# A change to a kernel

A Trainium2 kernel in raw Bass. Each change is traced through the code before it is run; then its result is given, and at the end why.

## The inputs

From the reference program:

~~~python
D_MODEL = 1024
BATCH = 1
SEQ = 1024
DEPTH = 2
DEC_BATCH = 1
DEC_SEQ = 256
PAST_LEN = 128
N_EVEN = (DEPTH + 1) // 2
N_ODD = DEPTH // 2
D_FF = 4 * D_MODEL
EPS = 1e-6
GDN_HEADS = 4
GDN_DK = 128
GDN_DV = 128
GDN_CONV = 5
GDN_CHUNK = 64
GDN_W = GDN_HEADS * GDN_DV
GDN_COLS = 4 * GDN_W + 4 * GDN_HEADS
RWKV_HEADS = 8
RWKV_N = 64
RWKV_W = RWKV_HEADS * RWKV_N
RWKV_DECAY_LORA = 64
RWKV_AAA_LORA = 64
RWKV_GATE_LORA = 128
RWKV_LN_EPS = 64e-5
RWKV_COLS = 3 * RWKV_W + 2 * RWKV_DECAY_LORA + 2 * RWKV_AAA_LORA + RWKV_GATE_LORA
P_EVEN = GDN_COLS + RWKV_COLS
MLA_HEADS = 8
MLA_Q_LORA = 256
MLA_KV_LORA = 128
MLA_NOPE = 128
MLA_ROPE = 64
MLA_V = 128
ROPE_BASE = 10000.0
Q_BLOCK = 128
P_ODD = MLA_Q_LORA + MLA_KV_LORA + MLA_ROPE
kernel_name = 'hybrid_gdn_rwkv7_mla_encoder'
~~~

The reference program's inputs, by name, type and shape:

~~~text
x_prompt: float32 [1, 1024, 1024]
x_sample: float32 [1, 256, 1024]
norm_mix_pre: float32 [2, 1024]
norm_mix_post: float32 [2, 1024]
norm_ffn_pre: float32 [2, 1024]
norm_ffn_post: float32 [2, 1024]
w_ff1: float32 [2, 1024, 4096]
w_ff2: float32 [2, 4096, 1024]
w_in_even: float32 [1, 1024, 3984]
w_out_even: float32 [1, 1024, 1024]
gdn_conv: float32 [1, 5, 1536]
gdn_A_log: float32 [1, 2, 4]
gdn_dt_bias: float32 [1, 2, 4]
gdn_o_norm: float32 [1, 128]
rwkv_mu: float32 [1, 2, 1920]
rwkv_w0: float32 [1, 2, 512]
rwkv_w2: float32 [1, 2, 64, 512]
rwkv_a0: float32 [1, 2, 512]
rwkv_a2: float32 [1, 2, 64, 512]
rwkv_g2: float32 [1, 128, 512]
rwkv_k_k: float32 [1, 512]
rwkv_k_a: float32 [1, 512]
rwkv_r_k: float32 [1, 8, 64]
rwkv_ln_g: float32 [1, 512]
rwkv_ln_b: float32 [1, 512]
w_in_odd: float32 [1, 1024, 448]
mla_q_norm: float32 [1, 256]
mla_w_q_b: float32 [1, 256, 1536]
mla_kv_norm: float32 [1, 128]
mla_w_kv_b: float32 [1, 128, 2048]
w_out_odd: float32 [1, 1024, 1024]
~~~

## The kernel

This version passes the check below. Parts that the changes do not touch are left out, as marked.

~~~python
import math
from contextlib import ExitStack
import numpy as np
import concourse.bass as bass
from concourse import mybir
F32 = mybir.dt.float32
F32R = mybir.dt.float32r
I32 = mybir.dt.int32
ACT = mybir.ActivationFunctionType
ALU = mybir.AluOpType
AX = mybir.AxisListType
P = 128
D = 1024
KB = D // P
T_PROMPT, T_SAMPLE = 1024, 256
NT = T_PROMPT + T_SAMPLE
# ... lines 17 to 22 left out
RH, RN = 8, 64
# ... lines 24 to 35 left out
LEVELS = 7
# ... lines 37 to 41 left out
def bcm(ap, m):
    return ap.unsqueeze(1).broadcast_to([ap.shape[0], m, ap.shape[1]])
class Chain:
    def __init__(self, eng, sem, i=None, per=0, before=0):
        self.eng, self.sem, self.i, self.per, self.before, self.n = eng, sem, i, per, before, 0
# ... lines 47 to 52 left out
class Env:
    def __init__(self, nc, stack, tag):
        self.nc, self.stack, self.tag, self.made = nc, stack, tag, []
    def sb(self, name, shape, dtype=F32):
        return self.stack.enter_context(self.nc.sbuf_tensor(f"{self.tag}_{name}", shape, dtype))
    def pair(self, name, shape):
        return [self.sb(f"{name}_{part}", shape, F32R) for part in ("high", "low")]
    def banks(self, n):
        return [self.stack.enter_context(self.nc.psum_tensor(f"{self.tag}_bank{i}", [P, 512], F32)) for i in range(n)]
# ... lines 62 to 68 left out
    pe.matmul(out, stationary[0], moving[0], start=start, stop=False)
    pe.matmul(out, stationary[0], moving[1], start=False, stop=False)
    return pe.matmul(out, stationary[1], moving[0], start=False, stop=stop)
def both(pair, *index):
    return tuple(part[index] for part in pair)
def residual_norm(nc, E, x_src, x_dst, hT, ident, gain_rows, X, g_post, g_pre, up=None, columns=None, rows_stored=None):
# ... lines 75 to 86 left out
    ps = [E.stack.enter_context(nc.psum_tensor(f"{E.tag}_ps{j}", [P, KB, P], F32)) for j in range(2)]
    (gains, eps_set, mix_squares, mix_root, mix_inverse, mix_scaled, x_updated, x_squares, x_root, x_inverse, h_ready,
     turned, high_done, low_done) = (
        E.sem(n) for n in ("gains", "eps_set", "mix_squares", "mix_root", "mix_inverse", "mix_scaled", "x_updated",
                           "x_squares", "x_root", "x_inverse", "h_ready", "turned", "high_done", "low_done"))
# ... lines 92 to 249 left out
        at = base + 3 * PADDED
# ... lines 251 to 279 left out
def in_projections(nc, E, hT, columns, gates, conv_w, mu, o_norm_w, conv_dst, shift_dst, z_dst, ins, after):
    CONV, SHIFT = CONV_BLOCKS // 3, RWKV_BLOCKS // 3
    TURNS = CONV + SHIFT
    LAST = TURNS - 1
    n_ab = 4 * GH
    H = (GW + n_ab) // 2
# ... lines 286 to 297 left out
    bank = E.banks(8)
# ... lines 299 to 302 left out
        E.sem(n) for n in ("multiplied", "copied", "taps_done", "silu_done", "conv_chain", "shift_chain",
                           "zeroed", "taps_loaded", "setup_chain"))
    z_loaded, o_norm_loaded, z_w_high, z_w_low, z_product, z_silu, z_done, ab_done = (
        E.sem(n) for n in ("z_loaded", "o_norm_loaded", "z_w_high", "z_w_low", "z_product", "z_silu", "z_done", "ab_done"))
# ... lines 307 to 508 left out
def feed_forward(nc, E, rows, ident, hT, acc, up, gain_rows, g_post, x_src, x_dst, stored_later=None):
    GB = 2
    GROUPS = D_FF // (GB * P)
    NQ = len(PIECES)
# ... lines 513 to 521 left out
    bank = [ups[j // 2][:, j % 2, :] for j in range(4)]
# ... lines 523 to 529 left out
        E.sem(n) for n in ("w1_high", "w1_low", "w2_high", "w2_low", "up_product", "relu_done",
                           "squared", "f_high", "f_low", "down_product", "added"))
# ... lines 532 to 534 left out
        E.sem(n) for n in ("gain_done", "eps_set", "mix_squares", "mix_root", "mix_inverse", "mix_scaled", "x_updated"))
    x_stored = stored_later or E.sem("x_stored")
    LAST = GROUPS - 1
    UP = GB * NQ
    DOWN = TILES * 2
    UNITS = [(q, b) for q in range(NQ) for b in range(GB)]
    BEFORE_FIRST = 4
    TURNS = ((4, 5), (6, 7), (8, 9))
# ... lines 543 to 552 left out
    with nc.Block() as block:
# ... lines 554 to 625 left out
        def _(act):
            def row(t):
# ... lines 628 to 685 left out
        def _(dve):
            def row(t):
# ... lines 688 to 737 left out
def prepare_tokens(nc, E, ins, ident, eps, gates, rates, conv_fm, shift_fm, fm_both, fm_dir, tm_both, tm_dir, first):
# ... lines 739 to 750 left out
        two(n, [P, RB, P]) for n in ("kk_raw", "k_a_part", "k_rest", "r_weighed", "rksum"))
# ... lines 752 to 758 left out
    bank = E.banks(8)
# ... lines 760 to 775 left out
    def blocks(ap):
# ... lines 777 to 781 left out
    with nc.Block() as block:
        @block.sync
        def _(sp):
            def load_rk(n):
                cols = slice(n * P, (n + 1) * P)
                sp.dma_start(rk[n % 2][:, :, :], shift_fm.rearrange("b p n -> p b n")[:, :, cols]).then_inc(rk_loaded[n % 2], 16)
            def load_qkv(n):
                cols = slice(n * P, (n + 1) * P)
# ... lines 790 to 962 left out
                act.activation(rates["G"][d][:, :, :], by_tile(bank[W_BANK[d]][:, 0:N_TH]), ACT.Copy).then_inc(s["rate_act_chain"], 1)
# ... lines 964 to 1087 left out
def mix_scopes(nc, phase, dram, ins, acc, gates, ident, conv_fm, shift_fm, stop, first):
# ... lines 1089 to 1092 left out
    with ExitStack() as own:
        def sb(name, shape):
            return own.enter_context(nc.sbuf_tensor(name, shape, F32))
# ... lines 1096 to 1102 left out
def recurrences(nc, E, ins, ident, rates, shift_fm, fm_both, fm_dir, tm_both, tm_dir, out):
    G, GR = 6, 4
    direction = [0, 1, 0, 0, 1, 1]
    width = [P, P, RN, RN, RN, RN]
    Q = 3
    quad = [0, 0, 1, 2, 1, 2]
    slot = [1 - d for d in direction]
    AHEAD = 3
# ... lines 1111 to 1122 stand in the diff
    A_ov = [None, None] + [E.sb(f"A_ov{g}", [P, GR, P]) for g in range(2, G)]
    fb = [E.sb(f"fb{d}", [P, 3, GH, P]) for d in range(2)]
# ... lines 1125 to 1131 left out
    S_r = [E.sb(f"S_r{d}", [P, RB, 2, RN]) for d in range(2)]
# ... lines 1133 to 1135 left out
    e_neg = [E.sb(f"e_neg{d}", [P, RB, EDGES]) for d in range(2)]
    KD = [E.sb(f"KD{d}", [P, GH, P]) for d in range(2)]
    grow, decay = E.sb("grow", [P, GH, P]), [E.sb(f"decay{d}", [P, GH, P]) for d in range(2)]
# ... lines 1139 to 1151 stand in the diff
    sums = [E.sb(f"sums{d}", [P, EDGES]) for d in range(2)]
    keep = [E.sb(f"keep{d}", [P, TILES]) for d in range(2)]
    ones = E.sb("ones", [P, P])
    ps = E.stack.enter_context(nc.psum_tensor(f"{E.tag}_ps", [P, 8, 512], F32))
# ... lines 1156 to 1172 stand in the diff
    ar_in = [E.sem(f"ar_in{d}") for d in range(2)]
# ... lines 1174 to 1176 left out
    def nth(per, i, o, k):
        return per * i + (per * o + k)
# ... lines 1179 to 1182 left out
    def heads(ap, n=P):
        return ap.rearrange("p (h n) -> p h n", n=n)
# ... lines 1185 to 1190 left out
    def pair_slots(b, pair):
        return ps[:, b, 0:4 * RN].rearrange("p (a b n) -> p b a n", a=2, n=RN)[:, pair, :, :]
    def rate(name, d, t):
        return bc(rates[name][d][:, bass.ds(t, 1), :].rearrange("p o h -> p (o h)"), P)
    def unit(u):
        m, q = divmod(u, RQ)
# ... lines 1197 to 1224 stand in the diff
        @block.sync
# ... lines 1226 to 1279 left out
        def _(pe):
# ... lines 1281 to 1292 left out
            def w_sums(i, o, d):
                pe.wait_ge(dir_in[d], nth(32, i, o, 32))
                for k in range(RB):
# ... lines 1296 to 1332 stand in the diff
                    pe.wait_ge(s["g_inner_out"], nth(LAST - 1, i, o, m))
                else:
# ... lines 1335 to 1348 stand in the diff
                for k in range(RB):
                    last = pe.transpose(ps[:, 0, k * P:(k + 1) * P], src[d][:, k, :], ident[:, :])
                last.then_inc(s["turned"], 1)
            def pairs(b, src, made, d, half):
# ... lines 1353 to 1358 left out
                last.then_inc(s[made], 1)
            def b_pairs(i, n):
# ... lines 1361 to 1363 left out
                else:
                    pe.wait_ge(s["b_masked"], 4 * i + n - 1)
                    pe.wait_ge(s["b_pairs_used"], 4 * i + n - 1)
# ... lines 1367 to 1390 stand in the diff
                    pe.wait_ge(s["inner_out"], X_UNITS * i + u + 1)
                pe.wait_ge(s["y_out"], UNITS * i + u + 1)
# ... lines 1393 to 1409 stand in the diff
                pe.wait_ge(s["k_pairs_used"], 4 * i + 1)
                for d in range(2):
                    for h in range(GR):
                        last = pe.matmul(ps[:, 4 + d, h * P:(h + 1) * P], fb[d][:, 0, h, :], S_g[d][:, h, :],
                                         start=True, stop=True)
# ... lines 1415 to 1420 stand in the diff
                last.then_inc(s["g_solved"], 1)
            def g_outs(i, d):
                pe.wait_ge(s["g_u"], 2 * i + d + 1)
                if d == 0:
                    pe.wait_ge(s["k_pairs_used"], 4 * i + 2)
                    pe.wait_ge(s["kdec"], 2 * i + 2)
# ... lines 1427 to 1474 left out
            def one_turn(i, more):
# ... lines 1476 to 1535 left out
                if more:
                    g_first(i, 1)
# ... lines 1538 to 1540 left out
                    pe.wait_ge(v_in[d], 16 * i + 16)
# ... lines 1542 to 1547 stand in the diff
                    gy(i, 1, 0)
# ... lines 1549 to 1590 left out
        def _(act):
# ... lines 1592 to 1594 left out
            def w_exp(i, o, d):
                act.wait_ge(s["w_sums"], nth(2, i, o, d + 1))
                act.activation(by_bank(e_pos[d]), edges_view(4 + 2 * d), ACT.Exp).then_inc(s["act_chain"], 1)
                act.wait_ge(s["act_chain"], nth(2, i, o, d + 1))
                act.activation(by_bank(e_neg[d]), edges_view(4 + 2 * d), ACT.Exp, scale=-1.0).then_inc(s["w_exp"], 1)
            def x_ones(q):
                act.activation(fixed_columns(Xp[q], 0), ident_columns(), ACT.Copy).then_inc(s["ones_set"], 1)
            def xt_ones():
                for q in range(1, Q):
                    act.activation(fixed_columns(XTp[q], 1), ident_columns(), ACT.Copy).then_inc(s["ones_set"], 1)
# ... lines 1605 to 1649 stand in the diff
            def u_copy(i, g):
                act.wait_ge(s["solved"], 4 * i + g - 1)
                act.activation(U[g], heads(ps[:, g + 2, 0:4 * RN], RN), ACT.Copy).then_inc(s["u"], 1)
            def one_turn(i, more):
                turned(i, 1, 0, 1)
                g_inner(i, 0, 4)
                g_y(i, 0, 4)
# ... lines 1657 to 1662 stand in the diff
                x_first(i, 2)
                y_copy(i, 0)
                xt_first(i, 2)
                for u in range(UNITS):
                    if 0 < u < X_UNITS:
# ... lines 1668 to 1673 stand in the diff
                        act.wait_ge(s["g_state"], 2 * i + 2)
                        g_ones()
                if more:
                    g_xt_first(i, 1)
# ... lines 1678 to 1689 left out
                if more:
# ... lines 1691 to 1700 left out
                    x_ones(2)
# ... lines 1702 to 1707 stand in the diff
                x_ones(q)
# ... lines 1709 to 1718 left out
            for i in range(TILES):
# ... lines 1720 to 1725 stand in the diff
            pool.memset(out[:, DVE_TILES:TILES, :], 0.0).then_inc(s["cleared"], 1)
            pool.wait_ge(s["sum_consts"], SUM_CONSTS)
            def g_rows(i, o, d):
# ... lines 1729 to 1767 stand in the diff
                first(i, 2)
                for u in range(1, 4):
                    mask(i, u)
                if more:
                    g_rows(i, 1, 0)
                for u in range(4, 9):
                    mask(i, u)
# ... lines 1775 to 1781 stand in the diff
                    for v in range(AHEAD + 1):
                        g_mask(i, 1, v)
# ... lines 1784 to 1786 left out
            for d in range(2):
                last_tile = TILES_P - 1 if d == 0 else TILES_P
                for name in ("exp_rest", "exp_last"):
# ... lines 1790 to 1797 stand in the diff
                g_mask(0, 0, v)
            for i in range(TILES):
                one_turn(i, i + 1 < TILES)
            pool.wait_ge(s["zt_product"], UNITS * TILES)
# ... lines 1802 to 1807 stand in the diff
                dve.wait_ge(s["g_sums"], nth(2, i, o, d + 1))
                link(dve.tensor_tensor(decay[d][:, :, :], heads(ps[:, 4 + d, :]), rate("G", d, t), ALU.subtract))
                dve.tensor_tensor(decay[d][:, :, :], decay[d][:, :, :], bcm(outside[d][:, :], GH),
                                  ALU.add).then_inc(s["g_shift"], 1)
            def gram(link, i, o, d):
                t = tile(d, i, o)
                dve.wait_ge(s["g_decay"], nth(2, i, o, d + 1))
                dve.wait_ge(s["gram"], nth(2, i, o, d + 1))
                v = pairs_view(6 - 2 * d)
                for h in range(GH):
                    link(dve.scalar_tensor_tensor((NTc[0][:, h, :], gY[:, h, :])[d], v[:, h, 0, :],
                                                  rates["neg_beta"][d][:, bass.ds(t, 1), h], decay[d][:, h, :],
# ... lines 1820 to 1839 stand in the diff
                dve.tensor_tensor(BT[d], BT[d], e_neg[d][:, :, inc_cols[d]], ALU.mult).then_inc(s["b_rows"], 1)
# ... lines 1841 to 1858 left out
            def k_masks(link, i, n):
# ... lines 1860 to 1864 left out
                dve.tensor_tensor(A_ov[g][:, :, :], v[:, :, 1, :], bcm(incl[d][:, :], GR), ALU.mult).then_inc(s["k_pairs_used"], 1)
            def rests(i, d):
                dve.scalar_tensor_tensor(rest[d][:, :, :], bc(e_pos[d][:, :, end_col[d]], 2), keep[d][:, bass.ds(i, 1)],
                                         bcm(head_cols[:, :], RB), ALU.mult, ALU.mult).then_inc(s["rest_made"], 1)
            def joins(link, i, u):
                m, q = unit(u)
# ... lines 1871 to 1883 stand in the diff
                dve.tensor_tensor(R[d], heads(tb[d][:, 1, :]), R[d], ALU.subtract).then_inc(s["g_right_out"], 1)
            def g_u(i, d):
                dve.wait_ge(s["g_solved"], 2 * i + d + 1)
                dve.tensor_tensor(U[d], heads(ps[:, 4 + d, :]), rate("beta", d, tile(d, i)), ALU.mult).then_inc(s["g_u"], 1)
# ... lines 1888 to 1986 left out
def gate_and_project(nc, E, ins, ident, mix, z_tm, tm_both, w_out, x_src, x_dst, g_post, g_pre, up):
# ... lines 1988 to 2007 left out
    ps = [E.stack.enter_context(nc.psum_tensor(f"{E.tag}_ps{j}", [P, 2, 512], F32)) for j in range(4)]
    gains, mix_squares, mix_root, mix_inverse, mix_scaled, x_updated, x_squares, x_root, x_inverse, h_ready = (
        E.sem(n) for n in ("gains", "mix_squares", "mix_root", "mix_inverse", "mix_scaled", "x_updated",
                           "x_squares", "x_root", "x_inverse", "h_ready"))
# ... lines 2012 to 2014 left out
        E.sem(n) for n in ("eps_set", "centred", "squared", "summed", "rooted", "inverse", "dve_chain",
                           "act_chain", "pool_chain", "used_g", "used_r"))
    w_high, w_low, turned, high_done, low_done, multiplied = (
        E.sem(n) for n in ("w_high", "w_low", "turned", "high_done", "low_done", "multiplied"))
# ... lines 2019 to 2032 left out
    with nc.Block() as block:
# ... lines 2034 to 2145 left out
        def _(pool):
# ... lines 2147 to 2153 left out
            def add(t):
# ... lines 2155 to 2165 left out
        def _(dve):
# ... lines 2167 to 2201 left out
            def rows(t):
# ... lines 2203 to 2235 left out
def latents(nc, E, ins, hT, spare, ql, kvl, kvlT, krA, krB, tables, row_scale, raw_weights):
# ... lines 2237 to 2253 left out
    bank = E.banks(8)
# ... lines 2255 to 2258 left out
        E.sem(n) for n in ("ones_loaded", "tables_loaded", "gains_loaded", "weights_loaded", "eps_set", "w_high", "w_low",
                           "swap_high", "swap_low", "multiplied", "squared", "q_high", "q_low", "raw_out", "sums", "rooted",
                           "row_rooted", "row_inverse", "row_done", "inverse", "normal", "kv_high", "kv_low", "terms",
                           "turned", "kr_high", "kr_done", "zeroed"))
    NQ = len(PIECES)
# ... lines 2264 to 2271 left out
    with nc.Block() as block:
# ... lines 2273 to 2287 left out
        def _(pe):
            def blocks(q):
# ... lines 2290 to 2320 left out
        def _(act):
# ... lines 2322 to 2347 left out
            for u in range(2):
                to, source = swapped(u)
# ... lines 2350 to 2442 left out
def attend(nc, E, ins, ident, ql, kvl, kvlT, krA, krB, tables, row_scale, raw_weights, out):
    NQ = len(PIECES)
# ... lines 2445 to 2447 left out
    GROUPS = ALL // GROUP
# ... lines 2449 to 2460 left out
    ps = E.stack.enter_context(nc.psum_tensor(f"{E.tag}_ps", [P, 8, 512], F32))
# ... lines 2462 to 2465 left out
        E.sem(n) for n in ("rows_turned", "rows_high", "rows_low", "w_flipped", "w_flipped_out", "wa_product", "wa_high",
                           "wa_low", "wrope_high", "wrope_low", "qa_product", "qa_high", "qa_low", "qr_product", "qr_terms",
                           "qr_turned", "qr_high", "qr_low"))
    scored, largest, shifted, exped, inverse, scaled, turned, high_done, low_done, weighted, written = (
        E.sem(n) for n in ("scored", "largest", "shifted", "exped", "inverse", "scaled", "turned", "high_done", "low_done",
                           "weighted", "written"))
# ... lines 2472 to 2487 left out
        at = n % GROUP
# ... lines 2489 to 2494 left out
    with nc.Block() as block:
# ... lines 2496 to 2502 left out
        def _(pe):
# ... lines 2504 to 2572 left out
            def turn(n):
# ... lines 2574 to 2578 left out
                to = turned_keys(n)
# ... lines 2580 to 2582 left out
            def weigh(i, part):
                k0, nk = keys(GROUP * i)
                blocks = nk // P
# ... lines 2586 to 2800 left out
def latent_tensors(nc, stack, spare):
    def pair(name, shape):
        return [stack.enter_context(nc.sbuf_tensor(f"{name}_{part}", shape, F32R)) for part in ("high", "low")]
    def one(name, shape, dtype=F32):
        return stack.enter_context(nc.sbuf_tensor(name, shape, dtype))
# ... lines 2806 to 2810 left out
def project_latent(nc, E, ins, ident, mix, w_out, x, g_post, g_pre, up):
# ... lines 2812 to 2822 left out
    ps = [E.stack.enter_context(nc.psum_tensor(f"{E.tag}_ps{j}", [P, 2, 512], F32)) for j in range(4)]
# ... lines 2824 to 2827 left out
        E.sem(n) for n in ("wv_loaded", "flipped", "flipped_out", "w_product", "w_high", "w_low", "high_done", "low_done",
                           "multiplied"))
    gains, eps_set, mix_squares, mix_root, mix_inverse, mix_scaled, x_updated, x_squares, x_root, x_inverse, h_ready = (
        E.sem(n) for n in ("gains", "eps_set", "mix_squares", "mix_root", "mix_inverse", "mix_scaled", "x_updated",
                           "x_squares", "x_root", "x_inverse", "h_ready"))
# ... lines 2833 to 2838 left out
    with nc.Block() as block:
# ... lines 2840 to 2929 left out
        def _(dve):
# ... lines 2931 to 2939 left out
            def rows(t):
# ... lines 2941 to 2967 left out
def program(nc, ins, outs, stop=99):
# ... lines 2969 to 2972 left out
    with ExitStack() as whole:
        def scope(tag):
            stack = ExitStack()
# ... lines 2976 to 2979 left out
        top.stack = whole
        acc = top.sb("acc", [P, TILES, D])
        gates = top.sb("gates", [P, TILES, 4 * GH])
        ident = top.sb("ident", [P, P])
# ... lines 2984 to 2999 left out
        def phase(tag, f, *args, **kw):
            stack, E = scope(tag)
# ... lines 3002 to 3009 left out
        def pair(stack, name):
            return [stack.enter_context(nc.sbuf_tensor(f"{name}_{part}", [P, KB, NT], F32R)) for part in ("high", "low")]
        first = FirstTokens(top, acc)
# ... lines 3013 to 3054 left out
def constants():
    s = np.arange(P)[:, None]
    t = np.arange(P)[None, :]
    mid = P // 2
# ... lines 3059 to 3063 left out
    c["c_head_cols"] = (s // RN == np.arange(2)[None, :]) * 1.0
    incl = np.stack([s <= t, s >= t]) * 1.0
    excl = np.stack([s < t, s > t]) * 1.0
    c["c_incl"], c["c_excl"] = incl, excl
    c["c_outside"] = (incl - 1.0) * 1e9
# ... lines 3069 to 3080 stand in the diff
    c["c_keep"] = keep
    inv = 1.0 / (np.float32(10000.0) ** (np.arange(0, ROPE, 2, dtype=np.float32) / np.float32(ROPE)))
    at = np.concatenate([np.arange(T_PROMPT), np.arange(T_SAMPLE)]).astype(np.float32)
    ang = (inv.astype(np.float32)[:, None] * at[None, :]).astype(np.float32)
    c["c_cos"] = np.concatenate([np.cos(ang), np.cos(ang)], 0)
# ... lines 3086 to 3101 left out
~~~

## The check

Each version is built for the chip and then run in the instruction-level simulator with its race detector on. The run must end, and the outputs must be finite and agree with the reference within bounds. A version can fail by a data race, a semaphore race, a deadlock, NaN or inf, wrong values, a read of memory that it has not written, or a refusal by the build. The simulator fills memory that was never written with NaN and refuses most reads of bytes that still belong to an earlier tile.

## Change 1, to the kernel above

~~~diff
--- before.py
+++ after.py
@@ -1111,12 +1111,16 @@
     LAST = LEVELS - 1
     EDGES = P + 1
     NTc = [E.sb(f"NT{q}", [P, GR, P]) for q in range(Q)]
-    Xp = [E.sb(f"X{q}", [P, 2, GR, P]) for q in range(Q)]
-    XTp = [E.sb(f"XT{q}", [P, 2, GR, P]) for q in range(Q)]
-    X = [Xp[quad[g]][:, slot[g], :, :] for g in range(G)]
-    XT = [XTp[quad[g]][:, slot[g], :, :] for g in range(G)]
+    HALF = P // 2
+    LOWER, UPPER = slice(0, HALF), slice(HALF, P)
+    BLOCK = GR * HALF
+    Xp = [E.sb(f"X{q}", [P, 2, GR, HALF]) for q in range(Q)]
+    XTp = [E.sb(f"XT{q}", [P, 2, GR, HALF]) for q in range(Q)]
+    XTw = [E.sb(f"XTw{q}", [P, 2, GR, P]) for q in range(Q)]
+    XT = [XTw[quad[g]][:, slot[g], :, :] for g in range(G)]
     NM = [E.sb(f"NM{j}", [P, GR, P]) for j in range(2)]
-    Y = [E.sb(f"Y{j}", [P, GR, P]) for j in range(2)]
+    Y = [E.sb(f"Y{j}", [P, GR, HALF]) for j in range(2)]
+    U_g = [E.sb(f"U_g{d}", [P, GR, P]) for d in range(2)]
     gNM, gY, gB = (E.sb(n, [P, GR, P]) for n in ("gNM", "gY", "gB"))
     A_o = [E.sb(f"A_o{g}", [P, GR, P]) for g in range(G)]
     A_v = [None, None] + [E.sb(f"A_v{g}", [P, GR, P]) for g in range(2, G)]
@@ -1139,13 +1143,18 @@
     B = [e[:, :, :].rearrange("p h n -> p (h n)")[:, 0:GR * P].rearrange("p (h n) -> p h n", n=P) for e in e_pos]
     BT, KT = [f[:, 0, :, :] for f in fd], [f[:, 1, :, :] for f in fd]
     R = [gNM[:, :, :], gY[:, :, :]] + [NM[g // 2 - 1][:, :, (g % 2) * RN:(g % 2 + 1) * RN] for g in range(2, G)]
-    U = [X[g][:, :, 0:width[g]] for g in range(G)]
+    U = [U_g[0][:, :, :], U_g[1][:, :, :]] + [Xp[quad[g]][:, slot[g], :, :] for g in range(2, G)]
+    def compact(ap):
+        return ap.rearrange("p h n -> p (h n)")[:, 0:BLOCK].rearrange("p (h n) -> p h n", n=HALF)
+    gYc = compact(gY[:, :, :])
     first_inverse = [gB[:, :, :], B[0], B[1]]
+    inner_blocks = [compact(b) for b in first_inverse]
     inc_cols = [slice(1, EDGES), slice(0, P)]
     exc_cols = [slice(0, P), slice(1, EDGES)]
     start_col, end_col = [0, P], [P, 0]
-    both_levels = E.sb("both_levels", [P, LEVELS, P])
-    first_level = E.sb("first_level", [P, P])
+    both_levels = E.sb("both_levels", [P, LAST, HALF])
+    first_level = E.sb("first_level", [P, HALF])
+    ident_c = E.sb("ident_c", [P, HALF])
     incl = [E.sb(f"incl{d}", [P, P]) for d in range(2)]
     excl = [E.sb(f"excl{d}", [P, P]) for d in range(2)]
     outside = [E.sb(f"outside{d}", [P, P]) for d in range(2)]
@@ -1156,17 +1165,15 @@
     RQ = Q - 1
     UNITS = LAST * RQ
     X_UNITS = UNITS - RQ
-    SUM_CONSTS, SHIFT_CONSTS, CONSTS, CLEARED = 16 * 3, 16 * 4, 16 * 6, 12
+    SUM_CONSTS, SHIFT_CONSTS, CONSTS, CLEARED = 16 * 3, 16 * 4, 16 * 6, 15
     DVE_TILES = 7
     PER_DVE, DVE_BEFORE = 36, 11
-    HALF = P // 2
-    LOWER, UPPER = slice(0, HALF), slice(HALF, P)
     names = ("sum_consts", "shift_consts", "consts", "cleared", "g_rows", "g_sums", "g_shift", "g_decay", "gram", "gram_used", "w_sums", "w_exp",
              "b_rows", "k_rows", "ar_ready", "turned", "turned_out", "b_pairs", "b_pairs_used", "k_pairs", "k_pairs_used",
-             "rest_made", "level_made", "b_masked", "first_made", "first_turned", "x_first", "xt_first", "ones_set",
+             "rest_made", "level_made", "ident_made", "b_masked", "first_made", "first_turned", "x_first", "xt_first", "ones_set",
              "g_merged", "g_first_masked", "g_first_made", "g_first_turned", "g_x_first", "g_xt_first", "g_ones_set",
-             "masked", "y_product", "inner_out", "y_out", "z_product", "zt_product", "x_joined", "xt_joined",
-             "g_masked", "gy_product", "g_inner_out", "gy_out", "gz_product", "gzt_product", "gx_joined", "gxt_joined",
+             "masked", "y_product", "inner_out", "widened", "y_out", "z_product", "zt_product", "x_joined", "xt_joined",
+             "g_masked", "gy_product", "g_inner_out", "g_widened", "gy_out", "gz_product", "gzt_product", "gx_joined", "gxt_joined",
              "kdec", "g_right", "g_right_out", "g_solved", "g_u", "g_outs", "g_outs_used", "g_state", "g_state_used",
              "state_scaled", "right", "right_out", "solved", "u", "outs", "outs_used", "dve_chain", "act_chain", "pool_tick")
     s = {n: E.sem(n) for n in names}
@@ -1197,28 +1204,32 @@
         return m + 1, q + 1
     def in_halves(ap, m):
         return ap.rearrange("p h (a b n) -> p (h a) b n", b=2, n=1 << m)
-    def mixed_halves(pair, m, first, h=None):
-        n, rows = 1 << m, pair[:, :, :, :]
-        at, blocks = (0, GR * P // (2 * n)) if h is None else (h * P, P // (2 * n))
-        step = GR * P if first == 0 else -GR * P
-        return bass.AP(rows.tensor, rows.offset + first * GR * P + at, [rows.ap[0], [2 * n, blocks], [step + n, 2], [1, n]])
-    def x_halves(q, m, h=None):
-        return mixed_halves(Xp[q], m, 1, h)
-    def quarter(bank, h, rows, cols):
-        return ps[rows, bank, h * P + cols.start:h * P + cols.stop]
+    def mixed_halves(pair, m, first, h=None, part=slice(0, P)):
+        n, rows = 1 << m, pair[part, :, :, :]
+        at, blocks = (0, BLOCK // (2 * n)) if h is None else (h * HALF, HALF // (2 * n))
+        step = BLOCK if first == 0 else -BLOCK
+        return bass.AP(rows.tensor, rows.offset + first * BLOCK + at, [rows.ap[0], [2 * n, blocks], [step + n, 2], [1, n]])
+    def x_halves(q, m, h=None, part=slice(0, P)):
+        return mixed_halves(Xp[q], m, 1, h, part)
+    def xt_halves(q, m, h=None, part=slice(0, P)):
+        return mixed_halves(XTp[q], m, 0, h, part)
+    def both_columns(ap):
+        return ap.rearrange("p h (a n) -> p (h a) n", n=HALF)
+    def out_block(bank, h, part):
+        return ps[part, bank, h * HALF:(h + 1) * HALF]
+    def out_blocks(bank, part=slice(0, P)):
+        return ps[part, bank, 0:BLOCK].rearrange("p (h n) -> p h n", n=HALF)
     def last_x(q, h):
-        return Xp[q][LOWER, slot[0], h, LOWER], Xp[q][UPPER, slot[1], h, UPPER]
+        return Xp[q][LOWER, slot[0], h, :], Xp[q][UPPER, slot[1], h, :]
     def last_xt(q, h):
-        return XTp[q][UPPER, slot[0], h, UPPER], XTp[q][LOWER, slot[1], h, LOWER]
-    def xt_halves(q, m):
-        return mixed_halves(XTp[q], m, 0)
-    def fixed_columns(pair, first):
-        rows = pair[:, :, :, :]
-        step = GR * P if first == 0 else -GR * P
-        return bass.AP(rows.tensor, rows.offset + first * GR * P, [rows.ap[0], [P, GR], [2, P // 2], [step + 1, 2]])
+        return XTp[q][UPPER, slot[0], h, :], XTp[q][LOWER, slot[1], h, :]
+    def fixed_columns(pair, first, part=slice(0, P)):
+        rows = pair[part, :, :, :]
+        step = BLOCK if first == 0 else -BLOCK
+        return bass.AP(rows.tensor, rows.offset + first * BLOCK, [rows.ap[0], [HALF, GR], [2, HALF // 2], [step + 1, 2]])
     def ident_columns():
-        rows = ident[:, :]
-        return bass.AP(rows.tensor, rows.offset, [rows.ap[0], [0, GR], [2, P // 2], [1, 2]])
+        rows = ident_c[:, :]
+        return bass.AP(rows.tensor, rows.offset, [rows.ap[0], [0, GR], [2, HALF // 2], [1, 2]])
     B_ORDER = ((0, 0), (1, 0), (0, 1), (1, 1))
     K_ORDER = ((0, 0), (0, 1), (1, 0), (1, 1))
     with nc.Block() as block:
@@ -1296,37 +1307,50 @@
                     last = pe.matmul(ps[:, 4 + 2 * d + k // 2, (k % 2) * EDGES:(k % 2 + 1) * EDGES],
                                      td[d][:, k * P:(k + 1) * P], sums[d][:, :], start=True, stop=True)
                 last.then_inc(s["w_sums"], 1)
-            def g_first(i, o):
-                pe.wait_ge(s["g_first_made"], nth(1, i, o, 1))
+            def level_y(q, m, bank, masked):
                 for h in range(GR):
-                    last = pe.transpose(ps[:, 0, h * P:(h + 1) * P], gB[:, h, :], ident[:, :])
-                last.then_inc(s["g_first_turned"], 1)
-            def last_y(q, bank, masked):
+                    for part in (LOWER, UPPER):
+                        last = pe.matmul(out_block(bank, h, part), masked[part, h, part], x_halves(q, m, h, part),
+                                         start=True, stop=True)
+                return last
+            def level(bank, stationary, moving):
+                for h in range(GR):
+                    for part in (LOWER, UPPER):
+                        last = pe.matmul(out_block(bank, h, part), stationary[part, h, :], moving[part, h, :], start=True, stop=True)
+                return last
+            def last_y(q, bank):
                 for h in range(GR):
                     x_fwd, x_bwd = last_x(q, h)
-                    pe.matmul(quarter(bank, h, UPPER, LOWER), masked[LOWER, h, UPPER], x_fwd, start=True, stop=True)
-                    last = pe.matmul(quarter(bank, h, LOWER, UPPER), masked[UPPER, h, LOWER], x_bwd, start=True, stop=True)
+                    pe.matmul(out_block(bank, h, UPPER), NTc[q][LOWER, h, UPPER], x_fwd, start=True, stop=True)
+                    last = pe.matmul(out_block(bank, h, LOWER), NTc[q][UPPER, h, LOWER], x_bwd, start=True, stop=True)
                 return last
             def last_zt(q, y):
                 for h in range(GR):
                     xt_fwd, xt_bwd = last_xt(q, h)
-                    pe.matmul(quarter(3, h, LOWER, UPPER), y[UPPER, h, LOWER], xt_fwd, start=True, stop=True)
-                    last = pe.matmul(quarter(3, h, UPPER, LOWER), y[LOWER, h, UPPER], xt_bwd, start=True, stop=True)
+                    pe.matmul(out_block(3, h, LOWER), y[UPPER, h, :], xt_fwd, start=True, stop=True)
+                    last = pe.matmul(out_block(3, h, UPPER), y[LOWER, h, :], xt_bwd, start=True, stop=True)
                 return last
+            def turn_first(q, bank):
+                for h in range(GR):
+                    for part in (LOWER, UPPER):
+                        last = pe.matmul(out_block(bank, h, part), first_inverse[q][part, h, part], ident[part, part],
+                                         start=True, stop=True)
+                return last
+            def g_first(i, o):
+                pe.wait_ge(s["g_first_made"], nth(1, i, o, 1))
+                turn_first(0, 0).then_inc(s["g_first_turned"], 1)
             def gy(i, o, v):
                 m = v + 1
-                pe.wait_ge(s["g_masked"], nth(LAST, i, o, m))
                 if v == 0:
                     pe.wait_ge(s["g_x_first"], nth(1, i, o, 1))
                     pe.wait_ge(s["g_ones_set"], nth(2, i, o, 2))
                 else:
                     pe.wait_ge(s["gx_joined"], nth(LAST - 1, i, o, v))
                 if m < LAST:
-                    for h in range(GR):
-                        last = pe.matmul(ps[:, 1, h * P:(h + 1) * P], gNM[:, h, :], x_halves(0, m, h), start=True, stop=True)
-                    last.then_inc(s["gy_product"], 1)
+                    pe.wait_ge(s["g_masked"], nth(LAST - 1, i, o, m))
+                    level_y(0, m, 1, gNM).then_inc(s["gy_product"], 1)
                 else:
-                    last_y(0, 1, gNM).then_inc(s["gy_product"], 1)
+                    last_y(0, 1).then_inc(s["gy_product"], 1)
             def gz(i, o, v):
                 m = v + 1
                 if m < LAST:
@@ -1335,14 +1359,10 @@
                     pe.wait_ge(s["gxt_joined"], nth(LAST, i, o, m - 1))
                 pe.wait_ge(s["gy_out"], nth(LAST, i, o, m))
                 if m < LAST:
-                    for h in range(GR):
-                        last = pe.matmul(ps[:, 2, h * P:(h + 1) * P], gB[:, h, :], gY[:, h, :], start=True, stop=True)
-                    last.then_inc(s["gz_product"], 1)
-                    for h in range(GR):
-                        last = pe.matmul(ps[:, 3, h * P:(h + 1) * P], gY[:, h, :], gB[:, h, :], start=True, stop=True)
-                    last.then_inc(s["gzt_product"], 1)
+                    level(2, inner_blocks[0], gYc).then_inc(s["gz_product"], 1)
+                    level(3, gYc, inner_blocks[0]).then_inc(s["gzt_product"], 1)
                 else:
-                    last_zt(0, gY).then_inc(s["gzt_product"], 1)
+                    last_zt(0, gYc).then_inc(s["gzt_product"], 1)
             def turn(i, n, d, src):
                 if n > 0:
                     pe.wait_ge(s["turned_out"], 4 * i + n)
@@ -1367,24 +1387,19 @@
                 pairs(4 + 2 * (n % 2), BT, "b_pairs", d, half)
             def first(i, q):
                 pe.wait_ge(s["first_made"], 2 * i + q)
-                for h in range(GR):
-                    last = pe.transpose(ps[:, 3 - q, h * P:(h + 1) * P], first_inverse[q][:, h, :], ident[:, :])
-                last.then_inc(s["first_turned"], 1)
+                turn_first(q, 3 - q).then_inc(s["first_turned"], 1)
             def y(i, u):
                 m, q = unit(u)
-                pe.wait_ge(s["masked"], UNITS * i + u + 1)
                 if m == 1:
                     pe.wait_ge(s["x_first"], 2 * i + q)
                     pe.wait_ge(s["ones_set"], 4 * i + 4)
                 else:
                     pe.wait_ge(s["x_joined"], X_UNITS * i + u - RQ + 1)
                 if m < LAST:
-                    for h in range(GR):
-                        last = pe.matmul(ps[:, u % 2, h * P:(h + 1) * P], NM[u % 2][:, h, :], x_halves(q, m, h),
-                                         start=True, stop=True)
-                    last.then_inc(s["y_product"], 1)
+                    pe.wait_ge(s["masked"], X_UNITS * i + u + 1)
+                    level_y(q, m, u % 2, NM[u % 2]).then_inc(s["y_product"], 1)
                 else:
-                    last_y(q, u % 2, NM[u % 2]).then_inc(s["y_product"], 1)
+                    last_y(q, u % 2).then_inc(s["y_product"], 1)
             def z(i, u):
                 m, q = unit(u)
                 if m < LAST:
@@ -1393,17 +1408,11 @@
                 if m < LAST:
                     if u > 0:
                         pe.wait_ge(s["x_joined"], X_UNITS * i + u)
-                    for h in range(GR):
-                        last = pe.matmul(ps[:, 2, h * P:(h + 1) * P], B[u % 2][:, h, :], Y[u % 2][:, h, :],
-                                         start=True, stop=True)
-                    last.then_inc(s["z_product"], 1)
+                    level(2, inner_blocks[1 + u % 2], Y[u % 2]).then_inc(s["z_product"], 1)
                 if u > 0:
                     pe.wait_ge(s["xt_joined"], UNITS * i + u)
                 if m < LAST:
-                    for h in range(GR):
-                        last = pe.matmul(ps[:, 3, h * P:(h + 1) * P], Y[u % 2][:, h, :], B[u % 2][:, h, :],
-                                         start=True, stop=True)
-                    last.then_inc(s["zt_product"], 1)
+                    level(3, Y[u % 2], inner_blocks[1 + u % 2]).then_inc(s["zt_product"], 1)
                 else:
                     last_zt(q, Y[u % 2]).then_inc(s["zt_product"], 1)
             def g_right(i):
@@ -1415,6 +1424,7 @@
                     last.then_inc(s["g_right"], 1)
             def g_solve(i, d):
                 pe.wait_ge(s["gxt_joined"], LAST * i + LAST)
+                pe.wait_ge(s["g_widened"], 2 * i + 2)
                 pe.wait_ge(s["g_right_out"], 2 * i + d + 1)
                 for h in range(GR):
                     last = pe.matmul(ps[:, 4 + d, h * P:(h + 1) * P], XT[d][:, h, :], R[d][:, h, :], start=True, stop=True)
@@ -1542,6 +1552,7 @@
                 for g in range(2, G):
                     right(i, g)
                 pe.wait_ge(s["xt_joined"], UNITS * i + UNITS)
+                pe.wait_ge(s["widened"], 4 * i + 4)
                 solve(i, 2)
                 solve(i, 3)
                 if more:
@@ -1605,45 +1616,59 @@
             def g_ones():
                 act.activation(fixed_columns(Xp[0], 0), ident_columns(), ACT.Copy).then_inc(s["g_ones_set"], 1)
                 act.activation(fixed_columns(XTp[0], 1), ident_columns(), ACT.Copy).then_inc(s["g_ones_set"], 1)
+            def place_first(q, made):
+                for part in (LOWER, UPPER):
+                    act.activation(fixed_columns(XTp[q], 0, part),
+                                   first_inverse[q][part, :, part].rearrange("p h (a b) -> p h a b", b=2), ACT.Copy).then_inc(made, 1)
             def g_xt_first(i, o):
                 act.wait_ge(s["g_first_made"], nth(1, i, o, 1))
-                act.activation(xt_halves(0, 0), in_halves(gB[:, :, :], 0), ACT.Copy).then_inc(s["g_xt_first"], 1)
+                place_first(0, s["g_xt_first"])
             def g_x_first(i, o):
                 act.wait_ge(s["g_first_turned"], nth(1, i, o, 1))
-                act.activation(x_halves(0, 0), in_halves(heads(ps[:, 0, :]), 0), ACT.Copy).then_inc(s["g_x_first"], 1)
+                act.activation(x_halves(0, 0), in_halves(out_blocks(0), 0), ACT.Copy).then_inc(s["g_x_first"], 1)
             def g_inner(i, o, v):
                 m = v + 1
                 if v == 0:
-                    act.wait_ge(s["g_xt_first"], nth(1, i, o, 1))
+                    act.wait_ge(s["g_xt_first"], nth(2, i, o, 2))
                     act.wait_ge(s["g_x_first"], nth(1, i, o, 1))
                     act.wait_ge(s["g_ones_set"], nth(2, i, o, 2))
                 else:
                     act.wait_ge(s["gxt_joined"], nth(LAST, i, o, v))
-                act.activation(in_halves(gB[:, :, :], m), xt_halves(0, m), ACT.Copy).then_inc(s["g_inner_out"], 1)
+                act.activation(in_halves(inner_blocks[0], m), xt_halves(0, m), ACT.Copy).then_inc(s["g_inner_out"], 1)
+            def widen(q, made):
+                for part in (LOWER, UPPER):
+                    act.activation(XTw[q][part, :, :, part].rearrange("p a h n -> p (a h) n"),
+                                   XTp[q][part, :, :, :].rearrange("p a h n -> p (a h) n"), ACT.Copy).then_inc(made, 1)
+            def g_widen(i):
+                act.wait_ge(s["gxt_joined"], LAST * i + LAST - 1)
+                widen(0, s["g_widened"])
+            def xt_widen(i, q):
+                act.wait_ge(s["xt_joined"], UNITS * i + X_UNITS - RQ + q)
+                widen(q, s["widened"])
             def g_y(i, o, v):
                 act.wait_ge(s["gy_product"], nth(LAST, i, o, v + 1))
-                act.activation(gY[:, :, :], heads(ps[:, 1, :]), ACT.Copy).then_inc(s["gy_out"], 1)
+                act.activation(gYc, out_blocks(1), ACT.Copy).then_inc(s["gy_out"], 1)
             def turned(i, n, d, part):
                 act.wait_ge(s["turned"], 4 * i + n + 1)
                 act.activation(BK[d][:, part, :], ps[:, 0, :], ACT.Copy).then_inc(s["turned_out"], 1)
             def xt_first(i, q):
                 act.wait_ge(s["first_made"], 2 * i + q)
-                act.activation(xt_halves(q, 0), in_halves(first_inverse[q], 0), ACT.Copy).then_inc(s["xt_first"], 1)
+                place_first(q, s["xt_first"])
             def x_first(i, q):
                 act.wait_ge(s["first_turned"], 2 * i + q)
-                act.activation(x_halves(q, 0), in_halves(heads(ps[:, 3 - q, :]), 0), ACT.Copy).then_inc(s["x_first"], 1)
+                act.activation(x_halves(q, 0), in_halves(out_blocks(3 - q), 0), ACT.Copy).then_inc(s["x_first"], 1)
             def inner(i, u):
                 m, q = unit(u)
                 if m == 1:
-                    act.wait_ge(s["xt_first"], 2 * i + q)
+                    act.wait_ge(s["xt_first"], 4 * i + 2 * q)
                     act.wait_ge(s["first_turned"], 2 * i + q)
                     act.wait_ge(s["ones_set"], 4 * i + 4)
                 else:
                     act.wait_ge(s["xt_joined"], UNITS * i + u - RQ + 1)
-                act.activation(in_halves(B[u % 2], m), xt_halves(q, m), ACT.Copy).then_inc(s["inner_out"], 1)
+                act.activation(in_halves(inner_blocks[1 + u % 2], m), xt_halves(q, m), ACT.Copy).then_inc(s["inner_out"], 1)
             def y_copy(i, u):
                 act.wait_ge(s["y_product"], UNITS * i + u + 1)
-                act.activation(Y[u % 2][:, :, :], heads(ps[:, u % 2, :]), ACT.Copy).then_inc(s["y_out"], 1)
+                act.activation(Y[u % 2][:, :, :], out_blocks(u % 2), ACT.Copy).then_inc(s["y_out"], 1)
             def right_copy(i, g):
                 act.wait_ge(s["right"], 4 * i + g - 1)
                 act.activation(R[g], heads(ps[:, g + 2, 0:4 * RN], RN), ACT.Copy).then_inc(s["right_out"], 1)
@@ -1657,6 +1682,7 @@
                 turned(i, 2, 1, 0)
                 g_y(i, 0, 5)
                 turned(i, 3, 1, 1)
+                g_widen(i)
                 xt_first(i, 1)
                 x_first(i, 1)
                 inner(i, 0)
@@ -1668,6 +1694,8 @@
                         inner(i, u)
                     if u > 0:
                         y_copy(i, u)
+                    if u >= X_UNITS:
+                        xt_widen(i, u - X_UNITS + 1)
                     if more and u in (6, 7):
                         decay_exp(i, 1, u - 6)
                     if more and u == 8:
@@ -1702,6 +1730,7 @@
                     g_y(i, 1, AHEAD)
                     turned(i + 1, 0, 0, 0)
                     w_exp(i, 1, 1)
+            act.wait_ge(s["ident_made"], 1)
             g_ones()
             xt_ones()
             for q in range(1, Q):
@@ -1720,6 +1749,7 @@
                 one_turn(i, i + 1 < TILES)
         @block.gpsimd
         def _(pool):
+            pool.tensor_tensor(ident_c[:, :], ident[:, LOWER], ident[:, UPPER], ALU.add).then_inc(s["ident_made"], 1)
             for d in range(2):
                 pool.memset(S_g[d][:, :, :], 0.0).then_inc(s["cleared"], 1)
                 pool.memset(S_r[d][:, :, :, :], 0.0).then_inc(s["cleared"], 1)
@@ -1729,39 +1759,38 @@
                 pool.sem_inc(s["pool_tick"], 1)
                 pool.tensor_tensor(grow[:, :, :], bcm(incl[d][:, :], GH), rate("g", d, tile(d, i, o)),
                                    ALU.mult).then_inc(s["g_rows"], 1)
+            def of_level(to, q, mask):
+                return pool.tensor_tensor(both_columns(to), both_columns(NTc[q][:, :, :]), bcm(mask, 2 * GR), ALU.mult)
             def g_first(i, o):
                 pool.wait_ge(s["gram_used"], nth(2, i, o, 2))
                 pool.tensor_tensor(NTc[0][:, :, :], NTc[0][:, :, :], gY[:, :, :], ALU.add).then_inc(s["g_merged"], 1)
                 pool.wait_ge(s["g_merged"], nth(1, i, o, 1))
-                pool.tensor_tensor(gB[:, :, :], NTc[0][:, :, :], bcm(both_levels[:, 0, :], GR),
-                                   ALU.mult).then_inc(s["g_first_masked"], 1)
+                of_level(first_inverse[0], 0, both_levels[:, 0, :]).then_inc(s["g_first_masked"], 1)
                 pool.wait_ge(s["g_first_masked"], nth(1, i, o, 1))
-                pool.tensor_tensor(gB[:, :, :], gB[:, :, :], bcm(ident[:, :], GR), ALU.add).then_inc(s["g_first_made"], 1)
+                pool.tensor_tensor(both_columns(first_inverse[0]), both_columns(first_inverse[0]), bcm(ident_c[:, :], 2 * GR),
+                                   ALU.add).then_inc(s["g_first_made"], 1)
             def first(i, q):
                 pool.wait_ge(s["b_masked"], 4 * i + 2 * q)
                 pool.wait_ge(s["level_made"], 1)
-                pool.tensor_tensor(first_inverse[q], NTc[q][:, :, :], bcm(first_level[:, :], GR),
-                                   ALU.mult).then_inc(s["first_made"], 1)
+                of_level(first_inverse[q], q, first_level[:, :]).then_inc(s["first_made"], 1)
             def g_mask(i, o, v):
                 if v > 0:
                     pool.wait_ge(s["gy_product"], nth(LAST, i, o, v))
-                pool.tensor_tensor(gNM[:, :, :], NTc[0][:, :, :], bcm(both_levels[:, v + 1, :], GR),
-                                   ALU.mult).then_inc(s["g_masked"], 1)
+                of_level(gNM[:, :, :], 0, both_levels[:, v + 1, :]).then_inc(s["g_masked"], 1)
             def mask(i, u):
                 m, q = unit(u)
                 if u >= 2:
                     pool.wait_ge(s["y_product"], UNITS * i + u - 1)
-                pool.tensor_tensor(NM[u % 2][:, :, :], NTc[q][:, :, :], bcm(both_levels[:, m, :], GR),
-                                   ALU.mult).then_inc(s["masked"], 1)
+                of_level(NM[u % 2][:, :, :], q, both_levels[:, m, :]).then_inc(s["masked"], 1)
             def kdec(i, d):
                 pool.wait_ge(gdn_in[d], 32 * i + 32)
                 pool.sem_inc(s["pool_tick"], 1)
                 pool.tensor_tensor(KD[d][:, :, :], heads(tb[d][:, 0, :]), rate("exp_rest", d, tile(d, i)),
                                    ALU.mult).then_inc(s["kdec"], 1)
             def one_turn(i, more):
-                for v in (4, 5):
-                    g_mask(i, 0, v)
-                    kdec(i, v - 4)
+                g_mask(i, 0, 4)
+                for d in range(2):
+                    kdec(i, d)
                 pool.wait_ge(s["rest_made"], 2 * i + 2)
                 first(i, 1)
                 mask(i, 0)
@@ -1775,7 +1804,7 @@
                 if more:
                     pool.wait_ge(s["g_sums"], 2 * i + 3)
                     g_rows(i, 1, 1)
-                for u in range(9, UNITS):
+                for u in range(9, X_UNITS):
                     mask(i, u)
                 if more:
                     g_first(i, 1)
@@ -1790,8 +1819,9 @@
                     pool.memset(rates[name][d][:, last_tile, :], 0.0).then_inc(s["cleared"], 1)
             for q in range(1, Q):
                 pool.tensor_copy(NTc[q][:, :, :], bcm(ident[:, :], GR)).then_inc(s["cleared"], 1)
+            pool.wait_ge(s["ident_made"], 1)
             pool.wait_ge(s["consts"], CONSTS)
-            pool.tensor_tensor(first_level[:, :], both_levels[:, 0, :], ident[:, :], ALU.add).then_inc(s["level_made"], 1)
+            pool.tensor_tensor(first_level[:, :], both_levels[:, 0, :], ident_c[:, :], ALU.add).then_inc(s["level_made"], 1)
             pool.wait_ge(s["cleared"], CLEARED)
             g_first(0, 0)
             for v in range(AHEAD + 1):
@@ -1802,6 +1832,8 @@
         @block.vector
         def _(dve):
             dve.memset(out[:, 0:DVE_TILES, :], 0.0).then_inc(s["cleared"], 1)
+            for q in range(Q):
+                dve.memset(XTw[q][:, :, :, :], 0.0).then_inc(s["cleared"], 1)
             dve.wait_ge(s["shift_consts"], SHIFT_CONSTS)
             def shift(link, i, o, d):
                 t = tile(d, i, o)
@@ -1820,20 +1852,20 @@
                                                   ALU.mult, ALU.mult))
                 dve.tensor_tensor(A_o[d][:, :, :], v[:, :, 1, :], decay[d][:, :, :], ALU.mult).then_inc(s["gram_used"], 1)
             def last_join(link, q):
-                link(dve.tensor_copy(XTp[q][LOWER, slot[0], :, UPPER], heads(ps[LOWER, 3, :])[:, :, UPPER]))
-                return dve.tensor_copy(XTp[q][UPPER, slot[1], :, LOWER], heads(ps[UPPER, 3, :])[:, :, LOWER])
+                link(dve.tensor_copy(XTw[q][LOWER, slot[0], :, UPPER], out_blocks(3, LOWER)))
+                return dve.tensor_copy(XTw[q][UPPER, slot[1], :, LOWER], out_blocks(3, UPPER))
             def gx(link, i, o, v):
                 m = v + 1
                 if m < LAST:
                     dve.wait_ge(s["gz_product"], nth(LAST - 1, i, o, m))
                     x = x_halves(0, m)
-                    dve.tensor_tensor(x, x, in_halves(heads(ps[:, 2, :]), m), ALU.add).then_inc(s["gx_joined"], 1)
+                    dve.tensor_tensor(x, x, in_halves(out_blocks(2), m), ALU.add).then_inc(s["gx_joined"], 1)
                 dve.wait_ge(s["gzt_product"], nth(LAST, i, o, m))
                 if m == LAST:
                     last_join(link, 0).then_inc(s["gxt_joined"], 1)
                     return
                 x = xt_halves(0, m)
-                dve.tensor_tensor(x, x, in_halves(heads(ps[:, 3, :]), m), ALU.add).then_inc(s["gxt_joined"], 1)
+                dve.tensor_tensor(x, x, in_halves(out_blocks(3), m), ALU.add).then_inc(s["gxt_joined"], 1)
             def b_rows(i, o, d):
                 dve.wait_ge(s["w_exp"], nth(2, i, o, d + 1))
                 dve.wait_ge(dir_in[d], nth(32, i, o, 32))
@@ -1871,13 +1903,13 @@
                 if m < LAST:
                     dve.wait_ge(s["z_product"], X_UNITS * i + u + 1)
                     x = x_halves(q, m)
-                    dve.tensor_tensor(x, x, in_halves(heads(ps[:, 2, :]), m), ALU.add).then_inc(s["x_joined"], 1)
+                    dve.tensor_tensor(x, x, in_halves(out_blocks(2), m), ALU.add).then_inc(s["x_joined"], 1)
                 dve.wait_ge(s["zt_product"], UNITS * i + u + 1)
                 if m == LAST:
                     last_join(link, q).then_inc(s["xt_joined"], 1)
                     return
                 x = xt_halves(q, m)
-                dve.tensor_tensor(x, x, in_halves(heads(ps[:, 3, :]), m), ALU.add).then_inc(s["xt_joined"], 1)
+                dve.tensor_tensor(x, x, in_halves(out_blocks(3), m), ALU.add).then_inc(s["xt_joined"], 1)
             def g_right(link, i, d):
                 dve.wait_ge(s["g_right"], 2 * i + d + 1)
                 link(dve.tensor_tensor(R[d], heads(ps[:, 4 + d, :]), rate("exp_G", d, tile(d, i)), ALU.mult))
@@ -3069,12 +3101,8 @@
     rate = -math.exp(-0.5)
     edge = np.arange(P + 1)[None, :]
     c["c_decay_sums"] = rate * (np.stack([s < edge, s >= edge]) * 1.0 - incl[:, :, mid:mid + 1])
-    levels = []
-    for m in range(LEVELS):
-        n = 1 << m
-        lower = ((s // n) % 2 == 0) & (t // n == s // n + 1)
-        levels.append(lower)
-    c["c_both_levels"] = (np.stack(levels) | np.stack(levels).transpose(0, 2, 1)) * 1.0
+    row, column = s % mid, np.arange(mid)[None, :]
+    c["c_both_levels"] = np.stack([row >> m == (column >> m) ^ 1 for m in range(LEVELS - 1)]) * 1.0
     keep = np.ones((2, P, TILES))
     keep[0, :, TILES_P - 1] = 0.0
     keep[1, :, TILES - TILES_P - 1] = 0.0
~~~

### Trace

1. The hunks, in order.
   - Buffers: `Xp`, `XTp`, `Y` narrow to 64 columns. `XTw` (3 × [P,2,GR,P]) and `U_g` are new, and `XT` and `U` are re-pointed.
   - Views and constants: `compact`, `gYc`, `inner_blocks`, `ident_c` are added; `both_levels` becomes [P,6,64] and `first_level` [P,64].
   - Semaphores: `CLEARED` 12→15; `ident_made`, `widened`, `g_widened` are new.
   - Address helpers: `mixed_halves`, `fixed_columns`, `out_block(s)`, `last_x`, `last_xt`.
   - PE: products in 64×64 blocks (banks 0–3), `turn_first` in place of transposes, level 6 reading `NTc`, new waits before the solves.
   - ACT: `place_first` (two increments), `widen`, compact copies.
   - Pool: `of_level`, `ident_c`, fewer masks.
   - DVE: three memsets, `last_join` into `XTw`, compact joins.
   - Constants: six levels of [128,64].

2. Space, per partition. `Xp` and `XTp` fall from 24 KiB to 12, and `XTw` adds 12. `Y` −2 KiB, `U_g` +4 KiB, `both_levels` 3584→1536 bytes (−2048), `first_level` −256, `ident_c` +256. The sum is zero, so space is as it was.

3. Do the hand-built addresses match the new pitch? `Xp[q]` has slot stride 4·64 = 256 = `BLOCK`. At m=5, n=32, h=3, `x_halves` starts at 256+192, with one block and second half at −256+32: slot 0, column 32. With h=None, blocks = 256/64 = 4, one per head. `in_halves(out_blocks(2), 5)` gives [P,4,2,32], the same shape. At m=0 both sides are [P,128,2,1]. `place_first` writes [64,4,32,2] from `first_inverse[q][part, :, part]` split into (32,2). The pieces agree, and each `part` keeps rows in their own partitions.

4. Is the compact algebra the old one? For m<6 the mask couples a row only to columns in its own 64-half. `row >> m == (column >> m) ^ 1` with row = s%64 yields the old lower-or-upper pairs inside each half. `of_level` applies it to both column halves, leaving unwanted values off the diagonal blocks, but readers take `masked[part, h, part]` and `first_inverse[q][part, h, part]`. `level` uses `inner_blocks` and compact Y, both wholly in-half. `turn_first` computes stationary.T @ identity, a transpose of the 64-block. The same numbers follow.

5. Level 6. The old mask was all ones on `[LOWER, UPPER]` and `[UPPER, LOWER]`, so `NTc[q][LOWER, h, UPPER]` equals the masked operand. The product lands in UPPER partitions, compact; `last_zt` reads `y[UPPER, h, :]` and writes LOWER partitions; `last_join` puts these in `XTw[q][LOWER, slot[0], :, UPPER]`. The old quarter had the same rows, columns and slot. Values hold.

6. Who fills the rest of `XT`? Diagonal blocks come from `widen` for both slots and halves; the opposite off-diagonal block stays zero from the DVE memset. Pool waits `s["cleared"], CLEARED` before `g_first(0, 0)`, so every later write to `XTw` descends from the memsets. Count: Pool 4 (states) + 1 (out) + 4 (rates) + 2 (`NTc`) = 11, DVE 1+3 = 4, total 15. It meets the constant exactly.

7. Can the solve read before widening? `g_solve` waits `g_widened` 2i+2, from two increments per tile. `solve(i, 2)` waits `widened` 4i+4, from two q of two. `xt_widen(i, q)` waits 12i+8+q: q=1 gives 9, the join of u=8 (m=5, q=1); q=2 gives 10. `g_widen` waits 6i+5, the m=5 join. DVE's following level-6 join writes blocks that `widen` does not touch. Ordered.

8. Might a new wait close a cycle? `g_widen` stands after `turned(i, 3, 1, 1)` on ACT, so PE must issue that turn before `g_solve`; the PE order is left out. Printed evidence: ACT's `turned(i, 3, ...)` precedes `inner(i, 0)`, and `g_right` waits on `k_pairs_used`. `xt_widen` sits at u=10, 11, whose joins at u=8, 9 do not depend on later ACT work. No printed line makes a cycle.

9. The changed counts. `xt_first` rises by two: q=1 gives 4i+2, q=2 gives 4i+4, as `4 * i + 2 * q` asks. `g_xt_first`: `nth(2, i, o, 2)`. Masks: u=0..9 are ten, `X_UNITS * i + u + 1`; GDN masks are v=0..3 ahead plus v=4, five, `nth(LAST - 1, ...)`. All match.

10. Removed waits: is `NTc` safe under PE's direct read? Write to read: masks of earlier levels read the same `NTc` after `b_masked` or `g_merged`, and PE waited for those masks. Read to overwrite: the Trainium skill states that matmuls complete in program order, so `last_y` is done when `zt_product` or `gzt_product` rises; DVE waits for it in the last join. For q≥1, the next tile's `b_pairs`, which DVE needs for its next masks, also follow on PE. Closed.

11. `kdec` loses the wait inside `g_mask(i, 0, 5)`. `g_mask(i, 0, 4)` still waits for the fourth `gy_product` of tile i. That chain starts with `g_ones_set`, which ACT raised only after `g_state` of tile i−1, the reader of `KD`. The old `KD` readers are finished.

12. Aliases. `U[g]` for g≥2 is a whole slot of `Xp[q]`, written by `u_copy` after `solved`, long after `last_y`; `x_ones` and `x_first` rebuild it. `R[2..5]` lie in `NM`, last read by y at u=8, 9, before `right` on PE. `inner(i, 0)` overwrites part of `first_inverse[1]`; it waits for both `place_first` copies and `first_turned`. `gYc` is read by `last_zt` before DVE writes `R[1]`. `U_g[d]` is rewritten only after the new `g_solved`, past the old `g_state`.

13. PSUM. `level_y` writes one bank from two row tiles, rows 0–63 to partitions 0–63 and 64–127 to 64–127. The Trainium skill's PSUM page quotes AWS against different row tiles in one bank, but measures collisions only within one bank × quadrant; these quadrants differ, and every product has `start=True` with nothing accumulated across blocks. Bank reuse stays behind `y_out` and the joins.

14. Startup. `ident_c` is made by Pool; ACT and Pool both wait `ident_made` before reading it. `ident` comes from an earlier phase. The DMA of `both_levels` is left out; its source and destination shrink alike.

15. Weighing. No step gives a fault. The riskiest new access is PE's read of `XTw` in the solves, assembled by three writes from two engines; `pe.wait_ge(s["widened"], 4 * i + 4)` with the `xt_joined` wait, and the `g_widened` pair for GDN, close it. What remains is unprinted code: PE's turn order and any leftover use of `X` or the old shapes. The forecast is that the version passes.

Verdict before the run: it passes the check (chance of passing: 87 in 100).

### Result

The version passed the check. It also gave the right result on a Trainium2 chip.

## Why change 1 passed

A near version failed with a data race:

~~~text
RaceCondition: Serialization hazard (Pool instruction with Q7 core 4 reading SBUF partitions 64-79 then Pool instruction with Q7 core 0 reading SBUF partitions 64-79): the earlier instruction is Pool instruction #149 and engine Pool is only synchronized with Pool instructions through #148 when the current instruction issues; two Q7 cores both reading, or both writing, the same 16 SBUF partitions at the same time can corrupt data and hang the Pool engine (seen on trn2 hardware). Make the Pool engine wait for the earlier instruction's completion before it issues the current one.
Earlier instruction:
[cut]
~~~

From that version to this one (the hunks that bear on the fault; 11 others are left out):

~~~diff
--- before.py
+++ after.py
@@ -1213,4 +1214,6 @@
     def xt_halves(q, m, h=None, part=slice(0, P)):
         return mixed_halves(XTp[q], m, 0, h, part)
+    def both_columns(ap):
+        return ap.rearrange("p h (a n) -> p (h a) n", n=HALF)
     def out_block(bank, h, part):
         return ps[part, bank, h * HALF:(h + 1) * HALF]
@@ -1308,5 +1311,5 @@
                 for h in range(GR):
                     for part in (LOWER, UPPER):
-                        last = pe.matmul(out_block(bank, h, part), masked[part, h, :], x_halves(q, m, h, part),
+                        last = pe.matmul(out_block(bank, h, part), masked[part, h, part], x_halves(q, m, h, part),
                                          start=True, stop=True)
                 return last
@@ -1331,5 +1334,5 @@
                 for h in range(GR):
                     for part in (LOWER, UPPER):
-                        last = pe.matmul(out_block(bank, h, part), first_inverse[q][part, h, :], ident[part, part],
+                        last = pe.matmul(out_block(bank, h, part), first_inverse[q][part, h, part], ident[part, part],
                                          start=True, stop=True)
                 return last
@@ -1614,7 +1617,11 @@
                 act.activation(fixed_columns(Xp[0], 0), ident_columns(), ACT.Copy).then_inc(s["g_ones_set"], 1)
                 act.activation(fixed_columns(XTp[0], 1), ident_columns(), ACT.Copy).then_inc(s["g_ones_set"], 1)
+            def place_first(q, made):
+                for part in (LOWER, UPPER):
+                    act.activation(fixed_columns(XTp[q], 0, part),
+                                   first_inverse[q][part, :, part].rearrange("p h (a b) -> p h a b", b=2), ACT.Copy).then_inc(made, 1)
             def g_xt_first(i, o):
                 act.wait_ge(s["g_first_made"], nth(1, i, o, 1))
-                act.activation(xt_halves(0, 0), in_halves(first_inverse[0], 0), ACT.Copy).then_inc(s["g_xt_first"], 1)
+                place_first(0, s["g_xt_first"])
             def g_x_first(i, o):
                 act.wait_ge(s["g_first_turned"], nth(1, i, o, 1))
@@ -1753,27 +1760,27 @@
                 pool.tensor_tensor(grow[:, :, :], bcm(incl[d][:, :], GH), rate("g", d, tile(d, i, o)),
                                    ALU.mult).then_inc(s["g_rows"], 1)
-            def of_level(to, q, mask, made):
-                for part in (LOWER, UPPER):
-                    pool.tensor_tensor(to[part, :, :], NTc[q][part, :, part], bcm(mask[part, :], GR), ALU.mult).then_inc(made, 1)
+            def of_level(to, q, mask):
+                return pool.tensor_tensor(both_columns(to), both_columns(NTc[q][:, :, :]), bcm(mask, 2 * GR), ALU.mult)
             def g_first(i, o):
                 pool.wait_ge(s["gram_used"], nth(2, i, o, 2))
                 pool.tensor_tensor(NTc[0][:, :, :], NTc[0][:, :, :], gY[:, :, :], ALU.add).then_inc(s["g_merged"], 1)
                 pool.wait_ge(s["g_merged"], nth(1, i, o, 1))
-                of_level(first_inverse[0], 0, both_levels[:, 0, :], s["g_first_masked"])
-                pool.wait_ge(s["g_first_masked"], nth(2, i, o, 2))
-                pool.tensor_tensor(first_inverse[0], first_inverse[0], bcm(ident_c[:, :], GR), ALU.add).then_inc(s["g_first_made"], 1)
+                of_level(first_inverse[0], 0, both_levels[:, 0, :]).then_inc(s["g_first_masked"], 1)
+                pool.wait_ge(s["g_first_masked"], nth(1, i, o, 1))
+                pool.tensor_tensor(both_columns(first_inverse[0]), both_columns(first_inverse[0]), bcm(ident_c[:, :], 2 * GR),
+                                   ALU.add).then_inc(s["g_first_made"], 1)
             def first(i, q):
                 pool.wait_ge(s["b_masked"], 4 * i + 2 * q)
                 pool.wait_ge(s["level_made"], 1)
-                of_level(first_inverse[q], q, first_level[:, :], s["first_made"])
+                of_level(first_inverse[q], q, first_level[:, :]).then_inc(s["first_made"], 1)
             def g_mask(i, o, v):
                 if v > 0:
                     pool.wait_ge(s["gy_product"], nth(LAST, i, o, v))
-                of_level(gNMc, 0, both_levels[:, v + 1, :], s["g_masked"])
+                of_level(gNM[:, :, :], 0, both_levels[:, v + 1, :]).then_inc(s["g_masked"], 1)
             def mask(i, u):
                 m, q = unit(u)
                 if u >= 2:
                     pool.wait_ge(s["y_product"], UNITS * i + u - 1)
-                of_level(NM[u % 2][:, 0, :, :], q, both_levels[:, m, :], s["masked"])
+                of_level(NM[u % 2][:, :, :], q, both_levels[:, m, :]).then_inc(s["masked"], 1)
             def kdec(i, d):
                 pool.wait_ge(gdn_in[d], 32 * i + 32)
~~~

The easiest place to break was Pool's masking. The compact layout needs only the two 64×64 diagonal blocks, which invites one Pool instruction per partition half.

The near version did that: `for part in (LOWER, UPPER):` around `pool.tensor_tensor(to[part, :, :], ...)`. The Q7 cores count from an operand's start partition, so on `UPPER` core 0 reads partitions 64-79, while in a full-height instruction core 4 does. That is the message's pair: core 4, then core 0, on 64-79, with Pool instruction #149 not waited for. Likely #149 is the full-height add ending `g_first`, since the wait on `g_first_masked` covers what precedes it, and the second is the `UPPER` half of the next `g_mask`.

The deciding rule comes from the message: two cores both reading, or both writing, the same 16 partitions need a completion wait between the instructions.

Here `of_level` is one instruction on all 128 partitions, `both_columns(to), both_columns(NTc[q][:, :, :]), bcm(mask, 2 * GR)`. Each core keeps its own 16 partitions. Unwanted off-diagonal values reach no product, because PE takes `masked[part, h, part]` and `first_inverse[q][part, h, part]`, and the partition split moves to ACT in `place_first`.

The trace in hindsight. No step asked which Q7 core touches which partitions. Step 4 noted that `of_level` masks both column halves, but only for the algebra, so the near version's hazard went unexamined.

Step 15 is false in "assembled by three writes from two engines": five instructions write each `XTw[q]`, one memset, two `widen` copies and two `last_join` copies. The other counts, the zero space sum, `CLEARED` 15 and the semaphore targets, recompute correctly.

Step 8's PE order, step 11's reader of `KD` and step 14's origin of `ident` rested on left-out lines. The pass settles the cycle doubt and leftover uses of `X` or old shapes. The right chip result showed no harm from step 13's row tiles sharing a bank.

To carry over. When a change narrows work to partition halves, check every Pool instruction's start partition: if it differs from that of a neighbouring Pool instruction on the same partitions, a completion wait is needed between them.
